# A change to a kernel

A Trainium2 kernel in Tile. Each change is traced through the code before it is run; then its result is given, and at the end why.

## The inputs

From the reference program:

~~~python
D_MODEL = 1024
BATCH = 1
SEQ = 256
DEPTH = 1
HG_HEADS = 4
HG_KDIM = 128
HG_VDIM = 128
HG_KWIDTH = HG_HEADS * HG_KDIM
HG_WIDTH = HG_HEADS * HG_VDIM
DA_HEADS = 4
DA_HEAD_DIM = 64
DA_WIDTH = DA_HEADS * 2 * DA_HEAD_DIM
MIX_WIDTH = HG_WIDTH + DA_WIDTH
IN_SIZES = (HG_KWIDTH, HG_KWIDTH, HG_WIDTH, HG_WIDTH, DA_WIDTH, DA_WIDTH, DA_WIDTH)
IN_WIDTH = sum(IN_SIZES)
D_FF = -(-8 * D_MODEL // (3 * 256)) * 256
CHUNK = 64
Q_BLOCK = 128
EPS = 1e-6
N_MOD = 6
GLA_HEADS = 4
GLA_DK = 128
GLA_DV = 256
GLA_QK = GLA_HEADS * GLA_DK
GLA_V = GLA_HEADS * GLA_DV
GLA_GATE_RANK = 16
GLA_GATE_TEMP = 16.0
RET_HEADS = 4
RET_DK = 256
RET_DV = 512
RET_QK = RET_HEADS * RET_DK
RET_V = RET_HEADS * RET_DV
ROPE_BASE = 10000.0
IN_SPLITS = (GLA_QK, GLA_QK, GLA_V, GLA_V, GLA_GATE_RANK, RET_QK, RET_QK, RET_V, RET_V, D_MODEL, D_MODEL)
D_IN = sum(IN_SPLITS)
N_GROUPS = 4
EXPERTS_PER_GROUP = 8
N_EXPERTS = N_GROUPS * EXPERTS_PER_GROUP
TOP_K_IN_GROUP = 2
EXPERT_HIDDEN = 512
def setup_inputs(seed=0):
    out = dict(first_inputs(seed))
    for name, value in second_inputs(seed + 1).items():
        if name != "x":
            out[name + "_2"] = value
    return out
def setup_inputs(seed=0):
    import zlib
    import numpy as np
    out = dict(_drawn_inputs(seed))
    spreads = {}
    factors = {'hgrn_gnorm_w': 3.169,
     'diff_lambda_k1': 5.668,
     'diff_lambda_q2': 5.68,
     'diff_subln_w': 7.13,
     'norm2_w': 5.772,
     'gla_norm_w_2': 11.398,
     'ret_norm_w_2': 11.847,
     'router_group_b_2': 9.086,
     'norm_ffn_w_2': 3.438,
     'router_expert_b_2': 8.0}
    for name, (base, spread) in spreads.items():
        noise = np.random.default_rng([zlib.crc32(name.encode()), seed]).standard_normal(out[name].shape)
        drawn = base * np.exp(spread * noise) if base else spread * noise
        out[name] = __import__('jax').numpy.asarray(drawn.astype(out[name].dtype))
    for name, factor in factors.items():
        out[name] = (out[name] * factor).astype(out[name].dtype)
    return out
~~~

## The kernel

This version passes the check below. Parts that the changes do not touch are left out, as marked.

~~~python
from contextlib import ExitStack
import concourse.bass as bass
import concourse.tile as tile
from concourse import mybir
from concourse._compat import with_exitstack
F32 = mybir.dt.float32
F32R = mybir.dt.float32r
I32 = mybir.dt.int32
AF = mybir.ActivationFunctionType
ALU = mybir.AluOpType
AX = mybir.AxisListType
PSUM = bass.MemoryType.PSUM
EPS = 1e-6
D = 1024
# ... lines 15 to 17 left out
NE = 32
NR = 4
NST = 7
# ... lines 21 to 23 left out
PIECES = ((0, 512), (512, 256), (768, 256))
# ... lines 25 to 40 left out
def _constants():
# ... lines 42 to 46 left out
    for n, m in enumerate(LEVELS):
# ... lines 48 to 53 left out
    for b, heads in enumerate(((0, 1, 2, 3), (0, 1, 2, 3))):
# ... lines 55 to 70 left out
def rows(a):
    return a.rearrange("t (p c) -> t p c", c=8)
def perm(a):
    return a.rearrange("t (c p) -> t p c", c=8)
class XT:
    def __init__(self):
        self.h, self.l, self.h4, self.l4 = [], [], [], []
    def add(self, h, l):
        self.h.append(h)
        self.l.append(l)
class Unit:
# ... lines 82 to 88 stand in the diff
        self.small = ent(tc.tile_pool(name="small", bufs=1))
        self.ps = ent(tc.tile_pool(name="ps", bufs=8, space=PSUM))
        self.st = ent(tc.tile_pool(name="st", bufs=NST))
    def psum(self):
        return self.ps.tile([128, 512], F32, name="acc")[:, :]
    def w4(self, dt=F32, n=1024):
        return self.p4.tile([128, n], dt, name="w4", tag="w4")[:, :]
    def w4b(self, i, dt=F32):
# ... lines 97 to 103 left out
    def load(self, view, c, n):
        t = self.st.tile([128, 2048], F32, name="stage", tag="stage")
# ... lines 106 to 126 left out
    def push(self, st, shape, parts, cb=None, rot=False, now=False, low=None):
        nc = self.nc
        n = shape[0] * shape[1]
        src, pat, kw = st, "p (a b) -> p a b", dict(a=shape[0])
        if rot:
            src, pat, kw = st.rearrange("p c (e two) -> p c two e", two=2), "p (a b c) -> p a b c", dict(a=shape[0], b=2)
# ... lines 133 to 145 left out
    def step(self):
# ... lines 147 to 149 left out
        for i, part in enumerate(u.parts):
            part(u.h, u.l)
# ... lines 152 to 155 left out
        if u.cb and not u.now:
            self.late.append(u.cb)
# ... lines 158 to 162 left out
    def run_late(self):
        late, self.late = self.late, []
        for f in late:
# ... lines 166 to 184 left out
        while (self.main or self.bg) if g is None else (g is self.main or g in self.bg):
            self.pump(1 + len(self.bg))
            self.run_late()
    def part_b(self, h, l, x, c0, nk, f, o, first, last):
        nc = self.nc
        for c in range(nk):
            ws = slice(c * 256 + f * 128, c * 256 + (f + 1) * 128)
            nc.tensor.matmul(o, h[:, ws], x.h[c0 + c], start=first and c == 0, stop=False)
            nc.tensor.matmul(o, h[:, ws], x.l[c0 + c], start=False, stop=False)
            nc.tensor.matmul(o, l[:, ws], x.h[c0 + c], start=False, stop=last and c == nk - 1)
    def part_a(self, p, h, l, x, c0, j0, n, tiles=(0, 1)):
        nc = self.nc
        for j in range(j0, j0 + n):
            c = c0 + j
# ... lines 199 to 204 left out
    def proj_b(self, w, col, ncol, x, cb, rot=False, name=None, start=None):
        for u in range(ncol // 256):
            p = []
            def part(f, p=p, u=u):
                def run(h, l):
                    if start and not u + f:
                        start()
                    if not f:
                        p.append(self.psum())
                    self.part_b(h, l, x, 0, 8, f, p[0][:, f * 256:(f + 1) * 256], True, True)
                return run
            self.push(self.load_b(w, col + 256 * u), (8, 256), [part(0), part(1)],
                      lambda u=u, p=p: (cb(u, p.pop()), u + 1 == ncol // 256 and self.ready.add(name)), rot)
    def proj_a(self, w, col, x, cb, name=None):
        p = []
        def part(c0, j0):
            def run(h, l):
                if not c0 + j0:
                    p.extend([self.psum(), self.psum()])
                self.part_a(p, h, l, x, c0, j0, 2)
            return run
# ... lines 226 to 229 left out
        for c0 in (0, 4):
            self.push(self.load_a(w, c0 * 128, col), (4, 512), [part(c0, 0), part(c0, 2)], done if c0 else None, now=True)
    def rows_a(self, w, nk, x, cb, start=None, before=None, ahead=None, mid=None):
        nc = self.nc
        p = []
        def block(c, j, h, l, ts, qs):
# ... lines 236 to 238 left out
            for t in ts:
                xh, xl = x.h[c][:, t * 128:(t + 1) * 128], x.l[c][:, t * 128:(t + 1) * 128]
                s = [slice(j * 1024 + q * 512, j * 1024 + (q + 1) * 512) for q in range(2)]
# ... lines 242 to 246 left out
        for g in range(0, nk, 2):
            parts = [lambda h, l, c=g + j, j=j: block(c, j, h, l, (0, 1), (0, 1)) for j in range(2)]
            st = self.load(w[g * 128:(g + 2) * 128, :].rearrange("(c p) n -> p c n", p=128), 2, 1024)
            self.push(st, (2, 1024), parts if g + 4 < nk else [])
# ... lines 251 to 259 left out
        held, self.queue = self.queue, []
        ahead and ahead()
        for t in range(2):
            for q in range(2):
                for i, u in enumerate(held):
# ... lines 265 to 275 left out
    def square_half(self, h, junk, ss, q):
        s = slice(q * 512, (q + 1) * 512)
        self.nc.scalar.activation(junk[:, s], h[:, s], AF.Square, accum_out=ss[:, q:q + 1])
    def mean_square(self, junk, src, ss, k):
        self.nc.scalar.activation(junk, src, AF.Square, scale=D ** -0.5, accum_out=ss[:, k:k + 1])
# ... lines 281 to 289 left out
    def mean_eps(self, ss):
# ... lines 291 to 293 left out
        nc.vector.tensor_scalar(v, v, 1.0 / D, EPS, op0=ALU.mult, op1=ALU.add)
# ... lines 295 to 299 left out
    def row_rstd(self, h, junk):
        ss = self.sm(2)
        for q in range(2):
            self.square_half(h, junk, ss, q)
        return self.inv_sqrt(self.mean_eps(ss))
# ... lines 305 to 307 left out
    def norm_tr(self, ps, xn, t):
        for c in range(8):
            i = c % 2
            self.nc.tensor.transpose(ps[c // 2][:, i * 256 + t * 128:i * 256 + (t + 1) * 128],
                                     xn[:, c * 128:(c + 1) * 128], self.ident)
    def norm_cols(self, ps, x, scale, shift=None, c0=0, c1=8):
        nc = self.nc
        for c in range(c0, c1, 2):
# ... lines 316 to 330 left out
    def bcast_row(self, ap, n, dt=F32):
        return bass.AP(tensor=ap.tensor, offset=ap.offset, ap=[[0, 128], [1, n]])
    def load_rows(self, eng, rows):
        rt, r0, c0 = self.w2()[:, :128], 0, sum(r for r, _ in self.col.values())
        for name, o, r in rows:
# ... lines 336 to 341 left out
            self.col[name + str(o) if o else name] = (r, c0 + r0)
            r0 += r
        return rt, c0, r0
    def columns(self, rows):
        nc = self.nc
        rt, c0, r = rows
        p = self.psum()
        nc.tensor.transpose(p[:, :r], rt[:r, :], self.ident[:r, :r])
        nc.vector.tensor_copy(self.cols[:, c0:c0 + r], p[:, :r])
    def c(self, name, i=0, n=1):
        c0 = self.col[name][1] + i
        return self.cols[:, c0:c0 + n]
    def start(self):
# ... lines 355 to 363 left out
        self.ident = cst[:, C_ID:C_ID + 128]
# ... lines 365 to 393 left out
        ps = [self.psum() for _ in range(4)]
# ... lines 395 to 399 left out
        self.acc = [self.open_banks()]
        for i, p in enumerate(ps):
            (nc.vector.tensor_copy if i % 2 else nc.scalar.copy)(tr[i], p)
# ... lines 403 to 406 left out
        ps = [self.psum(), self.psum()]
# ... lines 408 to 410 left out
    def load_ada01(self, n):
        return [self.load_b(self.t["w_ada"][0], part * 1024 + n * 256) for part in (1, 0)]
    def mm_ada01(self, sts):
        p = self.psum()
        for k, st in enumerate(sts):
            for c in range(8):
                j = c % 4
                self.nc.tensor.matmul(p[32 * j:32 * (j + 1), k * 256:(k + 1) * 256], self.spad[:, c, :], st[:, c, :],
# ... lines 419 to 424 left out
    def fin_ada01(self, m, n):
        nc, q = self.nc, self.psum()
        self.fin_ada(q, 0, m)
        s = slice(2 * n, 2 * n + 2)
# ... lines 429 to 431 left out
    def mm_ada(self, sts):
        nc = self.nc
        p = self.psum()
        for k, st in enumerate(sts):
            for j in range(4):
                nc.tensor.matmul(p[32 * j:32 * (j + 1), :], self.spad[:, 4 * k + j, :], st[:, j, :],
# ... lines 438 to 443 left out
    def fin_ada(self, q, o, *ms):
        for n, m in enumerate(ms):
            for i in range(4):
                self.nc.tensor.matmul(q[:, o + n * 4 + i:o + n * 4 + i + 1], m[:, i * 128:(i + 1) * 128], self.ones[:, 0:1], start=True, stop=True)
    def gate_tile(self, part):
        g = self.w4b(int(part == 5))
        a = self.t["b_ada"]
        self.nc.sync.dma_start(g, bass.AP(tensor=a.tensor, offset=a.offset + part * 1024, ap=[[0, 128], [1, 1024]]))
        self.modn[part] = g
    def ada(self, part):
        nc, t = self.nc, self.t
        if part in (2, 5):
            self.gate_tile(part)
        def mm(n):
            return self.mm_ada([self.load_a(t["w_ada"][0], k * 512, part * 1024 + n * 512) for k in range(2)])
        def fin(m):
            q = self.psum()
            if part in (2, 5):
# ... lines 462 to 465 left out
        def add(n, q):
            if part in (2, 5):
                g = self.modn[part][:, n * 512:(n + 1) * 512]
                nc.vector.tensor_add(g, g, q)
            else:
                nc.vector.tensor_add(self.modc[:, part - 1, n * 4:(n + 1) * 4], q[:, :4],
                                     self.c("b_ada3072", (part - 3) * 8 + n * 4, 4))
# ... lines 473 to 485 left out
        add(1, q)
    def decay_scores(self, q, k, b, es, out):
        nc = self.nc
        f = lambda a, n: a.rearrange("p (b i) -> p b i", i=n)
        at = [self.w2() for _ in range(2)]
        out += at
        for a in at:
            nc.gpsimd.memset(a, 0.0)
# ... lines 494 to 500 stand in the diff
        def expo(d, m):
            for x, sign in zip(halves(d, m), (-es, es)):
                nc.scalar.activation(x, x, AF.Exp, scale=sign)
        def factors(d, m):
            lo, hi = halves(d, m)
            nc.vector.tensor_mul(lo, lo, f(k, 2 * m)[:, :, :m])
            nc.vector.tensor_mul(hi, hi, f(q, 2 * m)[:, :, m:])
        ds = {}
        def ahead(n):
            lv = lambda i: LEVELS[i] if 0 <= i < len(LEVELS) else 0
            if lv(n + 1):
                factors(ds[n + 1], lv(n + 1))
            if lv(n + 2):
                expo(ds[n + 2], lv(n + 2))
            if lv(n + 3):
# ... lines 516 to 522 stand in the diff
        yield
        nc.scalar.activation(gk, gk, AF.Exp, scale=-es)
        nc.vector.tensor_mul(gq, gq, q)
        ahead(-3)
        yield
        nc.vector.tensor_mul(gk, gk, k)
        sx = self.w2()
        g3 = lambda a, h, c: a[:, h * 256 + c * 64:h * 256 + (c + 1) * 64]
        for h in range(4):
            nc.vector.tensor_scalar(sx[:, h * 64:(h + 1) * 64], g3(gk, h, 0), eb[:, h * 4 + 1:h * 4 + 2], None, op0=ALU.mult)
# ... lines 533 to 538 left out
        for i in range(2):
            for h in range(4):
                nc.tensor.matmul(p2[0:64, i * 256 + h * 64:i * 256 + (h + 1) * 64], g3(gk, h, 2 * i), g3(gq, h, 2 * i + 1), start=True, stop=True)
        for h in range(4):
            for c, qs in enumerate((g3(gq, h, 2), sx[:, 256 + h * 64:256 + (h + 1) * 64])):
                for half, ks in enumerate((sx[:, h * 64:(h + 1) * 64], g3(gk, h, 1))):
                    nc.tensor.matmul(px[half * 64:(half + 1) * 64, h * 128 + c * 64:h * 128 + (c + 1) * 64], ks, qs,
                                     start=True, stop=True, tile_position=(0, 64 * half))
        del gk, gq, sx
# ... lines 548 to 557 left out
        for n, m in enumerate(LEVELS):
# ... lines 559 to 579 left out
            def done(m=m, mask=mask, ps=ps):
                for i in range(2):
                    if m:
                        o4 = at[i].rearrange("p (h b i) -> p h b i", h=4, i=2 * m)[:, :, :, m:]
                        p4 = ps[0][:, i * 256:(i + 1) * 256].rearrange("p (h b i) -> p h b i", h=4, i=m)
                        m4 = mask.rearrange("p (b i) -> p b i", i=m)[:, None, :, :].to_broadcast([128, 4, 64 // m, m])
                    else:
                        o4, p4, m4 = f(at[i], 128), f(ps[i], 128), mask[:, None, :].to_broadcast([128, 4, 128])
# ... lines 588 to 596 left out
    def apply_scores(self, at, atx, i, h, o, v):
        nc = self.nc
        s = slice(h * 128, (h + 1) * 128)
# ... lines 600 to 602 left out
    def squares(self, ps, nh):
# ... lines 604 to 606 left out
        for b, p in enumerate(ps):
# ... lines 608 to 611 left out
    def gate(self, ps, nh, r, gate):
# ... lines 613 to 616 left out
        for b, p in enumerate(ps):
            y = self.w2()
            if gate is None:
                nc.vector.tensor_mul(y.rearrange("p (h v) -> p h v", h=per), p.rearrange("p (h v) -> p h v", h=per),
                                     r[:, b * per:(b + 1) * per, None].to_broadcast([128, per, dv]))
            else:
                for h in range(per):
                    s = slice(h * dv, (h + 1) * dv)
                    nc.vector.scalar_tensor_tensor(y[:, s], p[:, s], r[:, b * per + h:b * per + h + 1], gate(b)[:, s],
# ... lines 626 to 628 left out
    def tr(self, y):
        p = self.psum()
        for j in range(y.shape[1] // 128):
            self.nc.tensor.transpose(p[:, j * 128:(j + 1) * 128], y[:, j * 128:(j + 1) * 128], self.ident)
        return p
    def to_xt(self, p, w, dst, c0, i):
# ... lines 635 to 637 left out
        hi, lo = [v(a)[:, :, i * 128:(i + 1) * 128] for a in (dst.h4[c0 // 4], dst.l4[c0 // 4])]
        if n <= 2:
            for j in range(n):
                e = slice(j, 4, n)
# ... lines 642 to 644 left out
        else:
            u = v(self.w2())
            nc.vector.tensor_mul(u, v(p), w[:, :, None].to_broadcast([128, 4, 128]))
            self.split_x(hi, lo, u)
    def first(self):
# ... lines 650 to 659 left out
        loads = [lambda i=i, m=m: nc.sync.dma_start(lv[:, i, :], t[m])
                 for i, m in enumerate(("diff_lambda_q1", "diff_lambda_q2", "diff_lambda_k1", "diff_lambda_k2"))]
        rows = self.load_rows(loads, [
            ("hgrn_lb_logits", 0, 8), ("b_ada", 3072, 16), ("norm2_w", 0, 8), ("hgrn_gnorm_w", 0, 1),
            ("diff_subln_w", 0, 1), ("norm_mix_w_2", 0, 8), ("gla_gk_bias_2", 0, 4), ("gla_norm_w_2", 0, 2),
            ("ret_norm_w_2", 0, 16), ("norm_ffn_w_2", 0, 8), ("norm_final_w_2", 0, 8)])
# ... lines 666 to 669 left out
        def vectors(rows):
            self.columns(rows)
# ... lines 672 to 700 left out
        def hgrn():
# ... lines 702 to 725 left out
            ys = [self.gate([os[i]], 4, r[i], lambda b_, i=i: g[:, i * 512:(i + 1) * 512])[0] for i in range(2)]
# ... lines 727 to 736 left out
        def attention():
            yield from self.need("aq", "ak")
            def weights(n, i, heads):
# ... lines 740 to 744 left out
                for m in range(2):
                    for j, hd in enumerate(heads):
                        r = slice(m * 64, (m + 1) * 64)
# ... lines 748 to 773 left out
            for n, (i, heads) in enumerate(groups):
# ... lines 775 to 814 left out
            for i in range(2):
                nc.vector.tensor_mul(r[i], r[i], r0[i])
                ys.append(self.gate([os[i]], 4, r[i], None)[0])
# ... lines 818 to 823 left out
        def adas():
            for part in (2, 3, 4):
                yield from self.ada(part)
                yield
        def on_f(i, p):
            s = slice(i * 512, (i + 1) * 512)
            nc.scalar.activation(f[:, s], p, AF.Sigmoid)
            for j in range(2):
                hd = 2 * i + j
                s = slice(hd * 256, (hd + 1) * 256)
# ... lines 834 to 836 left out
        acc, tr = self.acc, self.tr_x
        cols = lambda n: self.norm_cols(tr, u, lambda k_: self.a1[:, k_:k_ + 1], lambda k_: self.modc[:, 0, k_:k_ + 1], 2 * n, 2 * n + 2)
        def quarter(qr, n, st, between=None):
            col, cb, name = cbs[n]
            def part(f0):
                def run(wh, wl):
                    if f0 and between:
                        between()
                    if len(acc) <= n:
                        acc.append(self.open_banks())
                    for pairs in (((wh, u.h), (wh, u.l)), ((wl, u.h),)):
                        for f_ in (f0, f0 + 1):
                            o = acc[n][f_ // 2][:, (f_ % 2) * 256:(f_ % 2 + 1) * 256]
                            for c in range(2):
                                ws, kc = slice(c * 512 + f_ * 128, c * 512 + (f_ + 1) * 128), qr * 2 + c
                                for wt, x in pairs:
                                    nc.tensor.matmul(o, wt[:, ws], x[kc], start=False, stop=wt is wl and kc == 7 and f_ % 2 == 1)
                return run
            def done():
                for i in range(2):
                    cb(i, acc[n].pop(0))
                self.ready.add(name)
            self.push(st, (2, 512), [part(0), part(2)], done if qr == 3 else None)
        def quarter_load(qr, n):
            st = self.load(w[qr * 256:(qr + 1) * 256, cbs[n][0]:cbs[n][0] + 512].rearrange("(c p) n -> p c n", p=128), 2, 512)
            two()
            return st
        self.rates = (0,)
        vec = vectors(rows)
# ... lines 866 to 873 left out
        for qr in range(4):
            for n in range(3):
                st = quarter_load(qr, n)
# ... lines 877 to 886 left out
                quarter(qr, n, st, (lambda qr=qr: rest[qr + 1]()) if n == 2 and qr < 3 else None)
# ... lines 888 to 915 left out
        def gate_0():
            ps = []
            def part(f, low):
                def run(wh, wl):
                    if not low:
                        ps.append(self.psum()[:, :256])
                    for c in range(8):
                        ws = slice(c * 256 + f * 128, c * 256 + (f + 1) * 128)
                        for w_, x in ((wh, u2.l),) if low else ((wh, u2.h), (wl, u2.h)):
                            nc.tensor.matmul(ps[f], w_[:, ws], x[c], start=not low and not c and w_ is wh, stop=low and c == 7)
                return run
# ... lines 927 to 931 left out
            self.push(self.load_b(t["w_ffn_gate"][0], 0), (8, 256), [part(f, low) for low in (False, True) for f in range(2)], done, low=nc.gpsimd)
# ... lines 933 to 942 left out
        gate = lambda g0: self.proj_b(t["w_ffn_gate"][0], g0, 256, u2, on_g(g0))
        up = lambda g0: self.proj_b(t["w_ffn_up"][0], g0, 256, u2, on_u(g0))
        def add_gated(i, q_, p, part):
            s = slice(q_ * 512, (q_ + 1) * 512)
            y = self.w2()
            nc.vector.tensor_mul(y, p, self.modn[part][:, s])
# ... lines 949 to 954 left out
        def turn(i):
# ... lines 956 to 964 left out
            part = lambda a, b: a[b // 4].rearrange("p (c t) -> p c t", c=4)[:, :, i * 128:(i + 1) * 128]
# ... lines 966 to 974 left out
            nc.scalar.activation(part(u2.h4, 4), us[1], AF.Copy)
            for b in (0, 4):
                (nc.vector if i else nc.gpsimd).tensor_sub(part(u2.l4, b), us[b // 4], part(u2.h4, b).bitcast(F32))
        def after_mix(i, q_, p):
# ... lines 979 to 981 left out
            for k in range(n):
                o = slice(k * 512 // n, (k + 1) * 512 // n)
                s = slice(q_ * 512 + o.start, q_ * 512 + o.stop)
# ... lines 985 to 1005 left out
        mixt.__init__()
        mixa.__init__()
        self.rates = (1,)
        self.bg += [g5, self.rope()]
        for g0 in range(0, DFF, 256):
            if g0:
                gate(g0)
            up(g0)
        fw = self.w4b(0)
        nc.sync.dma_start(fw, self.bcast_row(t["final_norm_w"], D))
# ... lines 1016 to 1040 left out
        def mean_squares(i, q_):
            s = slice(q_ * 512, (q_ + 1) * 512)
# ... lines 1043 to 1049 left out
        def start():
            fwn.append(self.w4())
            nc.sync.dma_start(fwn[0], self.bcast_row(t["norm_mix_w_2"], D))
            nc.gpsimd.tensor_mul(fwn[0], fwn[0], fw)
        def after_ff(i, q_, p):
# ... lines 1055 to 1061 left out
            for k in range(n):
                o = slice(k * w, (k + 1) * w)
                s = slice(q_ * 512 + o.start, q_ * 512 + o.stop)
# ... lines 1065 to 1078 left out
            s = slice(q_ * 512, (q_ + 1) * 512)
            y = self.x1[i]
            nc.gpsimd.tensor_mul(y[:, s], h[i][:, s], fw[:, s])
# ... lines 1082 to 1088 left out
        for i in range(2):
# ... lines 1090 to 1092 left out
            nc.vector.scalar_tensor_tensor(v2[:, 1:2], v2[:, 1:2], 1.0 / D, v2[:, 0:1], op0=ALU.mult, op1=ALU.add)
# ... lines 1094 to 1096 left out
    def rope(self):
# ... lines 1098 to 1100 left out
        nc.sync.dma_start(pi_, self.bcast_row(t["positions_2"], 256))
# ... lines 1102 to 1115 left out
        for i, off in enumerate((0.25, 0.0)):
# ... lines 1117 to 1130 left out
    def lead_load(self):
        nc, w = self.nc, self.t["w_in_2"][0]
        t = self.st.tile([128, 2048], F32, name="stage", tag="stage").rearrange("p (c n) -> p c n", c=8)
        for f, col in enumerate((3072, 0)):
# ... lines 1135 to 1142 left out
    def second(self):
# ... lines 1144 to 1156 left out
        def gla():
# ... lines 1158 to 1181 left out
            for i in range(2):
# ... lines 1183 to 1191 left out
                ys = self.gate(os, 4, r, lambda b_, i=i: gg[i][:, b_ * 512:(b_ + 1) * 512])
# ... lines 1193 to 1215 left out
        def on_lead():
            dg = self.w2()[:, :256]
            for i in range(2):
                nc.vector.tensor_scalar(dg[:, i * 128:(i + 1) * 128], self.ident, r1[i], None, op0=ALU.mult)
# ... lines 1220 to 1239 left out
        def part_k(wh, wl):
            pk.append(self.psum())
            for c in range(8):
                ws = slice(c * 128, (c + 1) * 128)
                for n, (wt, x) in enumerate(((wh, u.h), (wh, u.l), (wl, u.h))):
# ... lines 1245 to 1258 left out
        nc.vector.tensor_mul(self.trig, self.trig, rb[:, None, :].to_broadcast([128, 2, 256]))
        cosb = self.trig[:, 0:1, :].to_broadcast([128, 2, 256])
        sinb = self.trig[:, 1:2, :].to_broadcast([128, 2, 256])
        for n, base in enumerate((3088, 4112)):
# ... lines 1263 to 1275 left out
        def branch_gate(m):
            def cb(i, p):
                o = m[i // 2][:, (i % 2) * 512:(i % 2 + 1) * 512]
                nc.vector.tensor_mul(o.rearrange("p (e t) -> p e t", e=2), p.rearrange("p (e t) -> p e t", e=2),
                                     rb[:, None, :].to_broadcast([128, 2, 256]))
# ... lines 1281 to 1352 left out
        for g in range(4):
            ps = []
            def part(j, f, ps=ps, g=g):
                def run(wh, wl):
                    if not g + j + f:
                        self.drain()
                    if not j + f:
                        ps.extend([self.psum(), self.psum()])
                    self.part_b(wh, wl, rt, 8 * j, 8, f, ps[f][:, :256], j == 0, j == 1)
                return run
            def done(g=g, ps=ps):
                for f in range(2):
                    c = 2 * g + f
                    s = slice((c % 4) * 256, (c % 4 + 1) * 256)
# ... lines 1367 to 1370 left out
            for j in range(2):
                self.push(self.load_b(wr[1024 * j:1024 * (j + 1), :], 256 * g), (8, 256), [part(j, 0), part(j, 1)], done if j else None)
# ... lines 1373 to 1377 left out
        nc.sync.dma_start(br[:, 0:4], self.bcast_row(t["router_group_b_2"], 4))
        nc.sync.dma_start(br[:, 4:36], self.bcast_row(t["router_expert_b_2"], 32))
        def before():
            self.wr = self.w4()[:, :512].rearrange("p (c n) -> p c n", c=8)
            nc.gpsimd.memset(self.wr[:, :, 36:], 0.0)
            nc.vector.tensor_mul(self.wr[:, :, :36], wr[:, :, :36], self.c("norm_ffn_w_2", 0, 8)[:, :, None].to_broadcast([128, 8, 36]))
            self.swap()
            self.load_ahead(NFW)
            self.fw = self.w4()
            nc.sync.dma_start(self.fw, self.bcast_row(t["norm_ffn_w_2"], D))
# ... lines 1388 to 1390 left out
        self.r3, self.uh, self.ul, self.lp = [], [None, None], [None, None], [None, None]
# ... lines 1392 to 1398 left out
        def add_h(i, q_, p):
            n = 2 if i and q_ else 1
            for k in range(n):
                o = slice(k * 512 // n, (k + 1) * 512 // n)
                s = slice(q_ * 512 + o.start, q_ * 512 + o.stop)
# ... lines 1404 to 1407 left out
            if q_:
# ... lines 1409 to 1412 left out
                self.r3.append(self.inv_sqrt(self.mean_of(ss[i], 2 + i)))
# ... lines 1414 to 1416 left out
    def tr_0(self, i):
        if i:
            self.hf = self.w4()
            self.nc.gpsimd.tensor_mul(self.hf[:, :512], self.h[1][:, :512], self.fw[:, :512])
# ... lines 1421 to 1423 left out
        self.nc.scalar.copy(self.ht[i][:, :512], p)
        yield
        self.logits(i, 0, 4)
    def tr_1(self, i):
# ... lines 1428 to 1430 left out
        self.nc.scalar.copy(self.ht[i][:, 768:], p[1][:, :256])
        yield
        self.logits(i, 4, 8)
    def logits(self, i, c0, c1):
        nc = self.nc
        if not c0:
            self.lp[i] = self.psum()
        p = self.lp[i]
        for c in range(c0, c1):
# ... lines 1440 to 1442 left out
    def choose(self, i):
        nc, V, tl = self.nc, self.nc.vector, self.tl
        rev4, rev32 = self.cst[:, C_REV:C_REV + 4], self.cst[:, C_REV + 4:C_REV + 36]
        g4 = lambda a: a.rearrange("p (g e) -> p g e", g=4)
        lg = tl(36)
        V.scalar_tensor_tensor(lg, self.lp[i][:, :36], self.r3[i], self.br, op0=ALU.mult, op1=ALU.add)
        yield
        gl, el = lg[:, :4], lg[:, 4:]
        m, nm, f, e4, pen = tl(1), tl(1), tl(1), tl(4), tl(4)
# ... lines 1452 to 1457 left out
        gs = self.gs[i] = tl(1)
        nc.scalar.activation(tl(4), gl, AF.Exp, bias=nm, accum_out=gs)
# ... lines 1460 to 1462 left out
        em, e1, o1, em2, e2 = tl(32), tl(32), tl(32), tl(32), tl(32)
        V.scalar_tensor_tensor(g4(em), pen[:, :, None].to_broadcast([128, 4, 8]), 1e30, g4(el), op0=ALU.mult, op1=ALU.add)
        yield
        v1, f1, v2, f2 = tl(1), tl(1), tl(1), tl(1)
# ... lines 1467 to 1484 left out
    def place_of(self, i):
        nc, V = self.nc, self.nc.vector
        away = self.tl(32)
# ... lines 1488 to 1490 left out
        if self.cap < 64:
            V.tensor_scalar(away, self.rank[i], float(self.cap), 1000.0, op0=ALU.is_ge, op1=ALU.mult)
            V.tensor_add(self.place[i], self.place[i], away)
        self.spread(self.sp[:, i, :], i, 0)
        ex, v1, v2 = self.tl(1), *self.o[i][3:]
        nc.scalar.activation(ex, v1, AF.Exp, scale=-1.0, bias=v2)
        self.ex[i] = ex
    def gates_of(self, i):
        V, tl = self.nc.vector, self.tl
        o1, e2, f2 = self.o[i][:3]
        w1, w2, o2 = tl(1), tl(1), tl(32)
# ... lines 1502 to 1507 left out
        late = self.late[:, i, :]
        V.tensor_scalar(late, self.rank[i], float(self.cap), None, op0=ALU.is_ge)
        V.tensor_mul(late, late, self.G[i])
# ... lines 1511 to 1515 left out
        nc.tensor.matmul(p[:, :32], tri, self.M[i], start=not i, stop=True)
        self.rank[i] = p[:, :32]
        return p
    def route_0(self, i):
        nc, V = self.nc, self.nc.vector
        scr, used = self.w4(), [0]
        def tl(n):
            used[0] += n
# ... lines 1524 to 1530 stand in the diff
        yield next(t)
        next(t)
        V.scalar_tensor_tensor(perm(x), rows(self.h[0]), self.r3[0], rows(self.fw), op0=ALU.mult, op1=ALU.mult)
        yield
        next(t, 0)
# ... lines 1536 to 1541 stand in the diff
        for n, _ in enumerate(g):
            if n % 5 == 4:
                yield
        while not self.last:
            yield
        self.ranks(0)
        yield
        self.rt = self.w4(F32R)
# ... lines 1550 to 1552 left out
    def route_1(self, i):
        nc, V, x, hf = self.nc, self.nc.vector, self.x[1], self.hf
        nc.gpsimd.tensor_mul(hf[:, 512:], self.h[1][:, 512:], self.fw[:, 512:])
# ... lines 1556 to 1561 left out
            yield
        d0 = self.dispatch(0)
        g = self.choose(1)
        next(g), next(g)
        uh, ul = self.uh[1], self.ul[1] = self.w4(F32R), self.w4(F32R)
        next(d0)
        for q in range(2):
            k, s = slice(q * 4, (q + 1) * 4), slice(q * 512, (q + 1) * 512)
# ... lines 1570 to 1575 stand in the diff
        for _ in d0:
            pass
        for _ in self.place_of(1):
            pass
        p = self.psum()
        for i in range(2):
            nc.tensor.matmul(p[:, :32], self.ones, self.M[i], start=not i, stop=i == 1)
        for _ in self.dispatch(1):
# ... lines 1584 to 1590 left out
    def dispatch(self, i):
        nc = self.nc
        ps = []
        for c in range(0, 8, 2):
            p = self.psum()
            for j in range(2):
                s = slice((c + j) * 128, (c + j + 1) * 128)
                nc.tensor.matmul(p[:, j * 256:(j + 1) * 256], self.uh[i][:, s], self.sp[:, i, :], start=True, stop=False)
                nc.tensor.matmul(p[:, j * 256:(j + 1) * 256], self.ul[i][:, s], self.sp[:, i, :], start=False, stop=True)
            ps.append(p)
        yield
        for c in range(0, 8, 2):
# ... lines 1603 to 1606 left out
            else:
                nc.scalar.copy(o, p)
    def spread(self, o, i, e0):
        self.nc.vector.tensor_tensor(o.rearrange("p (e s) -> p e s", e=NR),
                                     self.cst[:, C_IOTA:C_IOTA + 64][:, None, :].to_broadcast([128, NR, 64]),
                                     self.place[i][:, e0:e0 + NR, None].to_broadcast([128, NR, 64]), op=ALU.is_equal)
    def tiles_e(self):
        def columns(kind, e, c0, n, split=False):
            w = self.weights(kind, e)
            yield self.load_tile(w[0][:, :, c0:c0 + n], 4, n)
            m = 2 if split else 4
            for c in range(0, 4, m):
                yield self.load_tile(w[1][:, c:c + m, c0:c0 + n], m, n)
# ... lines 1620 to 1625 left out
        for e in range(0, NE - 4, 2):
            for kind in ("gate", "up", "down"):
                yield from whole(kind, e)
        yield from whole("gate", NE - 4)
        yield from whole("up", NE - 4)
        yield from whole("gate", NE - 2)
        yield from columns("down", NE - 4, 0, 512)
        yield from whole("up", NE - 2)
        yield from columns("down", NE - 4, 512, 512)
        for c0, n in PIECES:
            yield from columns("down", NE - 2, c0, n, c0 + n == D)
# ... lines 1637 to 1645 left out
    def slot(self):
# ... lines 1647 to 1649 left out
        return (self.st, "stage") if kind == "S" else (self.early, f"early{n}") if kind == "E" else (self.st2, f"late{n}")
# ... lines 1651 to 1663 left out
    def slots_of(self, e0):
        nc, dsp = self.nc, self.sp
        if e0:
            for i in range(2):
                self.spread(dsp[:, i, :], i, e0)
        for i in range(2):
            nc.vector.tensor_mul(self.dg[:, i, :].rearrange("p (e s) -> p e s", e=NR),
                                 dsp[:, i, :].rearrange("p (e s) -> p e s", e=NR).bitcast(F32),
                                 self.G[i][:, e0:e0 + NR, None].to_broadcast([128, NR, 64]))
    def turn_slots(self):
        nc, p = self.nc, self.psum()
        for pr in range(2):
            for i in range(2):
                nc.tensor.transpose(p[:, pr * 256 + i * 128:pr * 256 + (i + 1) * 128], self.dg[:, i, pr * 128:(pr + 1) * 128], self.ident)
# ... lines 1678 to 1681 left out
    def fetch(self):
        nc, dsp = self.nc, self.sp
        for c in range(0, 8, 2):
            p = self.psum()
            for j in range(2):
                s = slice((c + j) * 128, (c + j + 1) * 128)
                for n, (src, i) in enumerate(((self.uh, 0), (self.ul, 0), (self.uh, 1), (self.ul, 1))):
                    nc.tensor.matmul(p[:, j * 256:(j + 1) * 256], src[i][:, s], dsp[:, i, :], start=n == 0, stop=n == 3)
            (nc.scalar.copy if c % 4 else nc.vector.tensor_copy)(self.xg[c // 4][:, c % 4:c % 4 + 2, :], p.rearrange("p (c s) -> p c s", c=2))
# ... lines 1691 to 1694 left out
    def combine(self, os, pr, y, s=slice(None), start=False, stop=False):
# ... lines 1696 to 1699 left out
    def pairs(self, y):
# ... lines 1701 to 1705 left out
        before, first = None, True
# ... lines 1707 to 1712 left out
        for rd in range(NE // NR - 1):
            for pr in range(2):
                self.hidden(self.xg, pr, hid)
                add(0)
                if pr:
                    add(1)
                self.hidden_rows(hid)
                if not pr:
                    add(1)
                    g = self.turn_slots()
# ... lines 1723 to 1728 stand in the diff
                    self.down(p, hid, [lambda c, w=w: w(c)[:, q * 512:(q + 1) * 512] for w in ws])
                    self.weigh(ys[q], p, g[:, pr:pr + 1])
                before = pr
                if rd == JOIN_ROUND and pr == 0:
                    for i in range(2):
# ... lines 1734 to 1739 stand in the diff
        ps = []
        for n in range(2):
            o = self.psum()
            ws = self.pair_e(8)
            for c in range(8):
                for j in range(2):
                    s0 = (2 * pr + j) * 64
                    nc.tensor.matmul(o[64 * j:64 * (j + 1), :], xg[c // 4][:, c % 4, s0:s0 + 64], ws[j](c),
# ... lines 1748 to 1755 left out
    def hidden_rows(self, hid):
        p = self.psum()
        h4 = hid.rearrange("s (p c) -> s c p", c=4)
        for c in range(4):
            self.nc.tensor.transpose(p[:, c * 128:(c + 1) * 128], h4[:, c, :], self.ident)
        self.nc.scalar.copy(hid, p)
# ... lines 1762 to 1766 left out
    def norm_weights(self):
        nc = self.nc
        self.fin_w, diag = self.w4(), self.w4()
        for c in range(8):
            nc.vector.tensor_scalar(diag[:, c * 128:(c + 1) * 128], self.ident, self.c("norm_final_w_2", c), None, op0=ALU.mult)
        def spread(q):
            p = self.psum()
            nc.tensor.matmul(p, self.ones, diag[:, q * 512:(q + 1) * 512], start=True, stop=True)
            nc.scalar.copy(self.fin_w[:, q * 512:(q + 1) * 512], p)
        return spread
    def part(self, y):
        nc = self.nc
        (_, _), (_, w1), (c2, w2) = PIECES
        last = self.w4()
        for i in range(2):
            nc.vector.tensor_copy(last[:, i * w2:(i + 1) * w2], y[i][1][:, w1:])
        def join():
            self.acc = [[y[i][0], y[i][1][:, :w1], self.psum()[:, :w2]] for i in range(2)]
            for i in range(2):
                nc.tensor.matmul(self.acc[i][2], self.ident, last[:, i * w2:(i + 1) * w2], start=True, stop=False, skip_group_check=True)
        return join
    def finish(self, y, last):
        nc, h = self.nc, self.h
        c2 = PIECES[2][0]
        hid = [self.gh[:, 512:], self.gh[:, :512]]
        self.hidden(self.xg, 0, hid[0])
# ... lines 1793 to 1799 stand in the diff
            self.weigh(t, p, gate[:, pr:pr + 1])
            return t
        p1, w1, y1 = {}, {}, {}
        def products(n, chunks=(0, 1, 2, 3)):
            c0, w = PIECES[n]
            if not chunks[0]:
                p1[n] = self.psum()[:, :w]
                t = [[self.tile_e()] for _ in range(2)]
# ... lines 1808 to 1813 left out
        def combine(pr, n, t, s=slice(None)):
            self.combine([self.acc[0][n], self.acc[1][n]], pr, t, s, stop=pr == 1)
        def squares(n):
            c0, w = PIECES[n]
            s = slice(c0, c0 + w)
            for i in range(2):
                nc.scalar.activation(hid[0][:, :w], self.acc[i][n], AF.Square, scale=D ** -0.5, accum_out=ss[i][:, n:n + 1])
                if n < 2:
                    nc.vector.tensor_mul(o[i][:, s], self.acc[i][n], self.fin_w[:, s])
        def half(q):
            p = self.psum()
            self.down(p, hid[0], [lambda c, w=w: w[:, c, :] for w in [self.tile_e() for _ in range(2)]])
            t = weigh(0, p, 512)
            def add():
                for n in ((1, 2) if q else (0,)):
                    c0, w = PIECES[n]
                    combine(0, n, t, slice(c0 - q * 512, c0 - q * 512 + w))
            return add
        adds = []
# ... lines 1833 to 1840 stand in the diff
        add = half(1)
        o = [self.w4(), self.w4()]
        products(0)
        add()
        products(1)
        combine(1, 0, y1[0])
        squares(0)
        products(2, (0, 1))
# ... lines 1849 to 1854 left out
        squares(2)
        r = []
        for i in range(2):
            v = self.sm(1)
            nc.vector.tensor_add(v, ss[i][:, 2:3], ss[i][:, 3:])
            r.append(self.inv_sqrt(v))
        for i in range(2):
            nc.scalar.activation(o[i][:, :512], o[i][:, :512], AF.Copy, scale=r[i])
# ... lines 1863 to 1883 stand in the diff
                for name, k in (("expert_w_gate_2", 8), ("expert_w_up_2", 8), ("expert_w_down_2", 4)):
                    w[name] = []
                    for half in range(2):
                        x = self.st.tile([128, 2048], F32, name="ovw", tag="stage")
                        nc.sync.dma_start(x.rearrange("p (c n) -> p c n", c=k // 2),
                                          t[name][0, bass.ds(e, 1)].rearrange("o (p c) n -> p (o c) n", c=k)[:, half * k // 2:(half + 1) * k // 2, :])
                        w[name].append(x)
                wd = w["expert_w_down_2"]
                gate = self.sm(2)
                nc.vector.tensor_copy(gate, self.late[:, :, bass.ds(e, 1)].rearrange("p i o -> p (i o)"))
                hid = self.w4().rearrange("p (f s) -> p f s", f=4)
                for f in range(4):
                    both = self.psum()
                    pg, pu = both[:, :256], both[:, 256:]
                    for p, name in ((pg, "expert_w_gate_2"), (pu, "expert_w_up_2")):
                        for c in range(8):
                            w4 = w[name][c // 4].rearrange("p (c m f) -> p c f m", c=4, f=4)
                            nc.tensor.matmul(p, w4[:, c % 4, f, :], ut[c // 4][:, c % 4, :], start=c == 0, stop=c == 7)
                    nc.scalar.activation(hid[:, f, :], pg, AF.Silu)
                    nc.vector.tensor_mul(hid[:, f, :], hid[:, f, :], pu)
                for i in range(2):
                    for q in range(2):
                        p = self.psum()
                        for f in range(4):
                            nc.tensor.matmul(p, hid[:, f, i * 128:(i + 1) * 128], wd[f // 2][:, (f % 2) * 1024 + q * 512:(f % 2) * 1024 + (q + 1) * 512],
                                             start=f == 0, stop=f == 3)
                        s = slice(q * 512, (q + 1) * 512)
                        nc.vector.scalar_tensor_tensor(h[i][:, s], p, gate[:, i:i + 1], h[i][:, s], op0=ALU.mult, op1=ALU.add)
        with tc.If(n > self.cap):
            for i in range(2):
                o = self.w4()
                r = self.row_rstd(h[i], o)
                nc.vector.scalar_tensor_tensor(o, h[i], r, self.fin_w, op0=ALU.mult, op1=ALU.mult)
                nc.sync.dma_start(self.out[0, i * 128:(i + 1) * 128, :], o)
    def run(self):
        tc = self.tc
        self.h = [self.const.tile([128, 1024], F32, name=f"h{i}") for i in range(2)]
        self.queue, self.late, self.main, self.bg, self.rates, self.n = [], [], None, [], (1,), 0
        self.ready, self.nu = set(), 0
        self.ne, self.te, self.loaded = 0, self.tiles_e(), []
        engines = mybir.EngineType
        with tc.tile_pool(name="p4", bufs=11, reuse_waits="tile") as self.p4, ExitStack() as left, ExitStack() as right:
            pool = lambda stack, name, bufs, **kw: stack.enter_context(tc.tile_pool(name=name, bufs=bufs, reuse_waits="tile", **kw))
            self.p2, self.p4b, self.px, self.ph = pool(left, "p2", 8), pool(left, "p4b", 1), pool(left, "px", 1), pool(right, "ph", 1, side="right")
# ... lines 1928 to 1942 left out
_INS = ["x", "c", "w_ada", "b_ada", "norm1_w", "w_in", "hgrn_lb_logits", "hgrn_gnorm_w", "diff_lambda_q1",
# ... lines 1944 to 1946 left out
        "norm_ffn_w_2", "router_group_w_2", "router_group_b_2", "router_expert_w_2", "router_expert_b_2",
        "expert_w_gate_2", "expert_w_up_2", "expert_w_down_2", "norm_final_w_2"]
@with_exitstack
def kernel_body(ctx: ExitStack, tc: tile.TileContext, t: dict, out: bass.AP, **kw):
    Net(ctx, tc, t, out, **kw).run()
def kernel(**inputs):
# ... lines 1953 to 1963 left out
    out = nc.dram_tensor("out_0_dram", (1, T, D), _mybir.dt.float32, kind="ExternalOutput").ap()
# ... lines 1965 to 1968 left out
~~~

## The check

Each version is built for the chip and then run in the instruction-level simulator with its race detector on. The run must end, and the outputs must be finite and agree with the reference within bounds. A version can fail by a data race, a semaphore race, a deadlock, NaN or inf, wrong values, a read of memory that it has not written, or a refusal by the build. The simulator fills memory that was never written with NaN and refuses most reads of bytes that still belong to an earlier tile. Tile gives a tile its slot at its first write; tiles of one tag take their slots in the order in which the code first writes them, while other ready work may be reordered; a deadlock over slots is found when the kernel is built. The race detector takes semaphore waits and drains, with what follows from them, as order. Queue order serves between TensorE's matmuls and transposes, except in the row-tile case below; on another engine it does not order a compute instruction's write after an earlier compute instruction's read, whatever the distance. It also counts as data races, when nothing orders them, two engines on one PSUM bank and 32-partition quadrant, reads included; two matmuls from different row tiles of one tiling mode into one bank and quadrant; and two Pool instructions in which different Q7 cores both read or both write the same 16 partitions, the cores being counted from each operand's start partition. A wait on an engine's compute instruction covers its earlier compute instructions. Most reads of SBUF or PSUM bytes last written under another tensor's name are refused, padding included.

## Change 1, to the kernel above

~~~diff
--- before.py
+++ after.py
@@ -82,7 +82,7 @@
     def __init__(self, h, l, low, parts, cb, now):
         self.h, self.l, self.low, self.parts, self.cb, self.now = h, l, low, parts, cb, now
 class Net:
-    def __init__(self, ctx, tc, t, out, cap=64):
+    def __init__(self, ctx, tc, t, out, cap=4):
         self.tc, self.nc, self.t, self.out, self.cap = tc, tc.nc, t, out, cap
         ent = ctx.enter_context
         self.const = ent(tc.tile_pool(name="const", bufs=1))
@@ -494,7 +494,7 @@
         def middle(m):
             d = self.w4()
             bm = f(b, 2 * m)
-            nc.gpsimd.tensor_sub(f(d, 2 * m), bm, bm[:, :, m - 1:m].to_broadcast([128, 512 // m, 2 * m]))
+            nc.vector.tensor_sub(f(d, 2 * m), bm, bm[:, :, m - 1:m].to_broadcast([128, 512 // m, 2 * m]))
             return d
         def halves(d, m):
             return f(d, 2 * m)[:, :, :m], f(d, 2 * m)[:, :, m:]
@@ -516,7 +516,7 @@
                 ds[n + 3] = middle(lv(n + 3))
         gk, gq = self.w4(), self.w4()
         b64 = f(b, 64)
-        nc.gpsimd.tensor_sub(f(gk, 64), b64, b64[:, :, 63:64].to_broadcast([128, 16, 64]))
+        nc.vector.tensor_sub(f(gk, 64), b64, b64[:, :, 63:64].to_broadcast([128, 16, 64]))
         nc.scalar.activation(gq, b, AF.Exp, scale=es)
         eb = self.sm(16)
         nc.scalar.activation(eb, b64[:, :, 63], AF.Exp, scale=es)
@@ -1524,7 +1524,7 @@
             return scr[:, used[0] - n:used[0]]
         self.tl = tl
         self.M, self.place, self.G, self.rank = [tl(32), tl(32)], [tl(32), tl(32)], [tl(32), tl(32)], [None, None]
-        self.late = tl(64).rearrange("p (i e) -> p i e", i=2)
+        self.late, self.rx = tl(64).rearrange("p (i e) -> p i e", i=2), tl(2)
         self.gs, self.ex, self.o = [None, None], [None, None], [None, None]
         x = self.x[0]
         t = self.tr_1(0)
@@ -1536,6 +1536,7 @@
         self.uh[0], self.ul[0] = self.w4(F32R), self.w4(F32R)
         nc.scalar.activation(self.uh[0], x, AF.Copy)
         nc.gpsimd.tensor_sub(self.ul[0], x, self.uh[0].bitcast(F32))
+        nc.gpsimd.tensor_copy(self.rx[:, 0:1], self.r3[0])
         yield
         g = self.choose(0)
         next(g)
@@ -1570,6 +1571,7 @@
             for o in (uh, x):
                 nc.scalar.activation(perm(o)[:, :, k], rows(hf)[:, :, k], AF.Copy, scale=self.r3[1])
             nc.gpsimd.tensor_sub(ul[:, s], x[:, s], uh[:, s].bitcast(F32))
+        nc.gpsimd.tensor_copy(self.rx[:, 1:2], self.r3[1])
         for _ in g:
             pass
         self.ranks(1)
@@ -1723,6 +1725,8 @@
                     self.slots_of((rd + 1) * NR)
                 else:
                     self.fetch()
+                    if rd == NE // NR - 2:
+                        spread = self.norm_weights()
                 ws = self.pair_e(4)
                 for q in range(2):
                     p = self.psum()
@@ -1734,6 +1738,8 @@
                         for q in range(2):
                             nc.tensor.matmul(y[i][q], self.ident, self.h[i][:, q * 512:(q + 1) * 512], start=False, stop=False,
                                              skip_group_check=True)
+        spread(0)
+        spread(1)
         return lambda: (add(0), add(1))
     def hidden(self, xg, pr, hid, between=None):
         nc = self.nc
@@ -1793,7 +1799,7 @@
         last()
         self.hidden_rows(hid[0])
         gate = self.turn_slots()
-        join, spread = self.part(y), self.norm_weights()
+        join = self.part(y)
         ss = [self.sm(4) for _ in range(2)]
         def weigh(pr, p, n):
             t = self.w4(F32R).rearrange("p (k n) -> p k n", k=2)[:, :, :n]
@@ -1833,8 +1839,6 @@
         def between():
             adds.append(half(0))
             join()
-            for q in range(2):
-                spread(q)
         self.hidden(self.xg, 1, hid[1], between)
         adds.pop()()
         self.hidden_rows(hid[1])
@@ -1863,21 +1867,22 @@
             nc.vector.scalar_tensor_tensor(o[i][:, c2:], self.acc[i][2], r[i], self.fin_w[:, c2:], op0=ALU.mult, op1=ALU.mult)
             nc.vector.tensor_scalar(o[i][:, 512:c2], o[i][:, 512:c2], r[i], None, op0=ALU.mult)
             nc.sync.dma_start(self.out[0, i * 128:(i + 1) * 128, :], o[i])
-        for n, (c0, w) in enumerate(PIECES):
-            for i in range(2):
-                (nc.vector.tensor_copy if i else nc.scalar.copy)(h[i][:, c0:c0 + w], self.acc[i][n])
     def overflow(self):
         nc, t, tc, h = self.nc, self.t, self.tc, self.h
         n = nc.values_load(self.maxcount[0:1, 0:1], min_val=0, max_val=256)
         with tc.If(n > self.cap):
             ut = [self.w4().rearrange("p (c s) -> p c s", c=4) for _ in range(2)]
-            x = self.w4()
+            x, fw = [self.w4(), self.w4()], self.w4()
+            nc.sync.dma_start(fw, self.bcast_row(t["norm_ffn_w_2"], D))
+            for i in range(2):
+                nc.vector.scalar_tensor_tensor(perm(x[i]), rows(h[i]), self.rx[:, i:i + 1], rows(fw), op0=ALU.mult, op1=ALU.mult)
+            for n, (c0, w) in enumerate(PIECES):
+                for i in range(2):
+                    (nc.vector.tensor_copy if i else nc.scalar.copy)(h[i][:, c0:c0 + w], self.acc[i][n])
             for c in range(8):
                 p = self.psum()
                 for i in range(2):
-                    s, o = slice(c * 128, (c + 1) * 128), slice(i * 512 + c % 4 * 128, i * 512 + (c % 4 + 1) * 128)
-                    nc.vector.tensor_add(x[:, o], self.uh[i][:, s].bitcast(F32), self.ul[i][:, s].bitcast(F32))
-                    nc.tensor.transpose(p[:, i * 128:(i + 1) * 128], x[:, o], self.ident)
+                    nc.tensor.transpose(p[:, i * 128:(i + 1) * 128], x[i][:, c * 128:(c + 1) * 128], self.ident)
                 nc.vector.tensor_copy(ut[c // 4][:, c % 4, :], p[:, :256])
             with tc.For_i(0, NE, 1) as e:
                 w = {}
~~~

### Trace

**Step 1. The hunks.**
1. `cap=64` becomes `cap=4`: read in `place_of`, `gates_of` and both `tc.If(n > self.cap)`.
2. `middle`: `tensor_sub` moves from GpSimd to VectorE; `w4` tiles.
3. The `gk` subtraction makes the same move.
4. `self.rx = tl(2)`: two more columns of the `w4` tile `scr`.
5. GpSimd copy of `r3[0]` to `rx[:, 0:1]`.
6. GpSimd copy of `r3[1]` to `rx[:, 1:2]`.
7. `norm_weights()` is called in `pairs` at `rd == 6`, after `fetch()`: two `w4` tiles.
8. `spread(0)`, `spread(1)` at the end of `pairs`: two `acc` PSUM tiles.
9. `finish` loses `norm_weights()`.
10. `between` loses the `spread` calls.
11. The copies `acc` to `h` move from `finish` into the first `If`. `x` becomes two `w4` tiles plus `fw`, rebuilt from `h`, `rx` and `fw`. The reads of `uh`/`ul` there go.

**Step 2. `cap=4`.** There are 256 tokens with 2 experts each, so 512 assignments over 32 experts, a mean of 16. Some expert holds at least 16, which exceeds 4. If `maxcount` holds the largest count (its write is left out), both `If` bodies run. `if self.cap < 64` also turns on two VectorE instructions. `away = (rank >= 4) * 1000` is added to `place`, so `is_equal` against 64 iota columns matches nothing for late tokens. `late = (rank >= 4) * G` selects exactly those tokens. The first instruction has one PSUM input (`rank` is `p[:, :32]`), which VectorE allows. Each assignment is counted once, either in a slot or in `late`.

**Step 3. Hunks 2 and 3.** Both inputs are views of `b`, a 128-partition operand, so they start in the same quadrant. The Trainium skill, "VectorE: DVE Perf Modes", ties the two-input hang to inputs starting in different quadrants, which is not the case here. For m = 64, `f(b, 128)` is [128, 8, 128] and the broadcast is `[128, 512 // 64, 128]` = [128, 8, 128], so the shapes agree. `d` and `gk` are written, then read by ScalarE; these are tracked tile accesses. The arithmetic is the same fp32 subtraction.

**Step 4. `rx`.** The printed `tl` calls give 192 + 64 + 2 in `route_0`. Per token tile they give about 36 + 11 + 5 + 160 + 4 + 33 + 34 = 283, so 258 + 566 = 824 of 1024, plus left-out calls. `rx[:, 0:1]` is written after the printed line that reads `r3[0]`. `rx[:, 1:2]` is written after the activations that scale by `r3[1]`. Both columns are written under `scr`'s name before `overflow` reads them. `scr` stays live until `overflow` through `self.late` as well.

Could two Pool instructions put different Q7 cores on the same 16 partitions? The neighbours `tensor_sub(ul, x, uh)` and the copies all start at partition 0 over 128 partitions, so core k keeps partitions 16k to 16k+15 in each.

**Step 5. `w4` slots at `rd == 6` (11 slots).** Live at that point among printed names: `scr`, `uh[0]`, `ul[0]`, `uh[1]`, `ul[1]`, possibly `rt`, and others whose allocation is left out (`xg`, `gh`, `ys`, `dg`). `diag` is first written just after the last `fetch()` in the loop, which reads `uh`/`ul`. Hunk 11 removes the `overflow` reads of those four tiles, so by the printed lines they are released after this `fetch()`. `diag` takes a slot and is held until `spread(1)`. `fin_w` is first written in `spread(0)`. The new demand of 2 follows a release of 4. `diag`'s writes depend only on `ident` and `cols`, and `fetch()` does not depend on them, so no cycle forms.

**Step 6. PSUM at the end of `pairs` (8 banks).** `y[0][0..1]` and `y[1][0..1]` hold 4 banks. `spread(q)` takes one bank, writes all 512 columns with `start=True`, and `nc.scalar.copy` frees it. Its tile is separate from `y`, so its `start` clears only its own bank's bits, as the Trainium skill, "PSUM — Partial Sum Buffer", states for the zero region. `fin_w` is complete before `squares(0)` reads it.

**Step 7. Is `h` still the input to the FFN norm?** The new line is `scalar_tensor_tensor(perm(x[i]), rows(h[i]), rx[:, i], rows(fw))`, the same form as in `route_0`. The printed writers of `h` after routing were the copies now removed from `finish`. The join matmul at `JOIN_ROUND` only reads `h`. The moved copies come after the rebuild in code order, and the write-after-read on `h[i]` is a tracked dependency, on VectorE for i = 1 and across to ScalarE for i = 0. The layout `perm` matches the old `uh + ul`, which was a split of `perm(x)`. The transpose for c = 0 reads `x[i][:, 0:128]`, and for c = 7 it reads `x[i][:, 896:1024]`; both are fully written. `fw` is loaded by DMA before its read. For tile 1, (h·fw)·r becomes (h·r)·fw, which is a rounding difference only.

**Step 8. PSUM inside the first `If`.** `self.acc` is `[y[i][0], y[i][1][:, :w1], psum()[:, :w2]]` for two i, so 6 banks now stay live into the `If`, leaving 2. The copies read all six pieces first and depend only on the rebuild, which needs no PSUM. The transpose loop takes one tile per c. At c = 0 and c = 1 it can use the two free banks, each freed by its `tensor_copy`, so it advances even if the six `acc` tiles were held to the end of the block. In `For_i`, `both` at f = 0 to 3 is freed by Silu and `tensor_mul`, and each down-projection `p` is freed by its `scalar_tensor_tensor`. No point needs three live tiles.

Could two engines share a bank? The copies for i = 0 run on ScalarE and for i = 1 on VectorE, in different tiles. The `finish` reads of `acc` lie outside the `If`, and Tile serialises same-bank accesses of two engines within one tile.

**Step 9. `w4` inside the `If`.** `ut` ×2, `x` ×2, `fw`, `scr` and `fin_w` make 7. `hid` adds 1 in the loop, giving 8 at most. Before the change the count was `ut` ×2, `x`, `uh`/`ul` ×4, `scr`, `fin_w` = 9. The demand falls by 2.

**Step 10. The overflow path now running.** `gate` is copied from `late[:, :, ds(e, 1)]` for e = 0 to 31, within 32 columns. Each trip takes 6 `stage` tiles against `NST = 7`. Gate weights are loaded as `(p c)` with c = 8, so row p·8 + c matches `perm`. The hidden index `m f` with f = 4 matches `(p c)` with k = 4 for the down weights: `wd[f // 2]`, column block `f % 2`. `pg` finishes its group (c = 7) before `pu`'s `start` clears the bank's bits, and the data stays. `h += p * gate`, then the second `If` renormalises `h` and rewrites `out`. That DMA overwrites `finish`'s DMA to the same rows. The order is a tracked write-after-write across the `If` boundary; the call site of `overflow` is left out.

**Step 11. Weighing.** No printed line gives a fault that is certain. The riskiest new access is the read of the six `acc` banks inside the `If` together with the overwrite of `h`. It is closed by the rebuild lines standing before the copies, and by two free banks being enough. A slot deadlock from left-out `w4` holders or a fault in the newly executed loop remains possible but is not shown. The forecast is a pass.

Verdict before the run: it passes the check (chance of passing: 72 in 100).

### Result

The version deadlocked.

~~~text
DeadlockException: Deadlock detected!
Tile acc_9259 (needed by I-9232, BassTileLoopBlock from kernel.py::1887) is waiting for a slot of tag 'acc' (without tag= or offset=, a tile's tag is its name) of pool 'ps' (bufs=8); only 6 of that tag's slots are held (by acc_7188, acc_7189, acc_7190, acc_7191, acc_9014, acc_9015), but this control-flow block can't start until as many are free as its body uses.
If the tiles on a line above must be live at the same time, raise bufs= for their tag or give some of them another tag.
  line 1970, in kernel: with _tile.TileContext(nc) as tc:
~~~

## Trying a fix

The `For_i` block of line 1887 waits for `acc_9259` while six of the eight slots of `ps` are held. Six is the size of `self.acc`: four banks of `y` and the two `psum()[:, :w2]` of `join`. All six are taken outside the `If`. The change put their last reads, the copies into `h`, inside it; likely their release then falls after the whole `If`, although those copies precede the loop. Two free slots do not suffice: the body names four `both` and four `p`, and must find its need free at entry. Step 8 counted live tiles instead. The six need a last reader before the `If`, yet `h` must stay intact for the rebuild. Two `w4` tiles filled in `finish` supply both; copying back into `h` there would spoil `x`.

~~~diff
--- before.py
+++ after.py
@@ -1868,6 +1868,10 @@
             nc.vector.tensor_scalar(o[i][:, 512:c2], o[i][:, 512:c2], r[i], None, op0=ALU.mult)
             nc.sync.dma_start(self.out[0, i * 128:(i + 1) * 128, :], o[i])
+        self.hn = [self.w4(), self.w4()]
+        for n, (c0, w) in enumerate(PIECES):
+            for i in range(2):
+                (nc.vector.tensor_copy if i else nc.scalar.copy)(self.hn[i][:, c0:c0 + w], self.acc[i][n])
     def overflow(self):
-        nc, t, tc, h = self.nc, self.t, self.tc, self.h
+        nc, t, tc, h = self.nc, self.t, self.tc, self.hn
         n = nc.values_load(self.maxcount[0:1, 0:1], min_val=0, max_val=256)
         with tc.If(n > self.cap):
@@ -1876,8 +1880,5 @@
             nc.sync.dma_start(fw, self.bcast_row(t["norm_ffn_w_2"], D))
             for i in range(2):
-                nc.vector.scalar_tensor_tensor(perm(x[i]), rows(h[i]), self.rx[:, i:i + 1], rows(fw), op0=ALU.mult, op1=ALU.mult)
-            for n, (c0, w) in enumerate(PIECES):
-                for i in range(2):
-                    (nc.vector.tensor_copy if i else nc.scalar.copy)(h[i][:, c0:c0 + w], self.acc[i][n])
+                nc.vector.scalar_tensor_tensor(perm(x[i]), rows(self.h[i]), self.rx[:, i:i + 1], rows(fw), op0=ALU.mult, op1=ALU.mult)
             for c in range(8):
                 p = self.psum()
~~~

All six `acc` tiles now end before the `If`, as in the kernel that built. `self.h` keeps the input of the rebuild, and `hn` takes the loop's sums and feeds the second `If`. The `w4` count becomes `hn` 2, `scr`, `fin_w`, `ut` 2, `x` 2, `fw` and `hid`: 10 of 11, equal to the old kernel's printed count. Left-out holders and the overflow loop, now run with `cap=4`, remain the risks; a pass is likelier. Chance of passing: 77 in 100.

The patched version passed the check.

The run confirms that, with the six banks last read in `finish`, the loop block can be scheduled and the rest of the change passes; the patched version was not run on a chip. It does not show where Tile releases a tile read inside an `If`, which the cause marks as likely. The patch cures the fault. It gives up the conditional copies, which run on every call again, and takes two `w4` slots.

## Why change 1 failed

The rule is in the message: this control-flow block, the `For_i`, does not start until as many slots of tag `acc` are free as its body uses. The message does not print the number required, but 2 is too few. Before the change the copies out of `self.acc` stood in `finish`, so the banks were released ahead of the `If`, and the loop did not compete with them.

On a chip. The build stops while the instructions are being ordered, so no program exists and nothing reaches a chip.

The trace in hindsight. Step 8 reached the place and counted 6 banks held and 2 free correctly, then closed it with "No point needs three live tiles." It assumed without checking that the body of `For_i` takes and returns slots one tile at a time, as the unrolled `for c in range(8)` loop was taken to do. The entry rule comes from the message, but the printed code showed the exposure: 8 `self.psum()` calls in a dynamic loop body, `bufs=8`, and six outer tiles newly read inside the enclosing `If`. The step should have stayed open.

Step 11 repeated the error with "two free banks being enough" and looked for a slot deadlock among `w4` holders instead of `ps`.

Step 9 leaves `hid` out of its earlier count of 9, which is 10 with it; against 8 the fall of 2 stands. The patched version spends that fall on the two tiles of `hn`. Step 7 leaves the `scalar_tensor_tensor` into `h[i][:, s]` in the loop out of its printed writers of `h`, without harm, since that line comes after the rebuild.

To carry over. When a change moves the last read of a pool tile into a `tc.If` that contains a `tc.For_i`, count that tile as held when the loop starts. Compare the slots left for its tag with the slots of that tag that the loop body uses, for which the number of tiles it allocates, up to `bufs`, is the safe estimate, not with the peak live at one moment. The rule in the message is for any control-flow block, so the same comparison serves for a tile that still holds a slot when such a block is to start and that the block itself does not use.
